# A change to a kernel

A Trainium2 kernel in Tile. Each change is traced through the code before it is run; then its result is given, and at the end why.

## The inputs

From the reference program:

~~~python
D_MODEL = 1024
BATCH = 1
SEQ = 256
DEPTH = 1
HEAD_DIM = 64
DSA_GROUPS = ((128, 1), (512, 4), (2048, 16))
DSA_HEADS_PER_GROUP = 4
DSA_HEADS = DSA_HEADS_PER_GROUP * len(DSA_GROUPS)
MOBA_HEADS = 8
MOBA_BLOCK = 256
MOBA_TOPK = 3
MOBA_Q_CHUNK = 64
D_FF = ((8 * D_MODEL // 3 + 127) // 128) * 128
DSA_WIDTH = DSA_HEADS * HEAD_DIM
MOBA_WIDTH = MOBA_HEADS * HEAD_DIM
DSA_OUT = DSA_HEADS_PER_GROUP * HEAD_DIM
IN_WIDTH = 3 * DSA_WIDTH + 3 * MOBA_WIDTH + 2 * D_MODEL
EPS = 1e-6
NEG = -1e30
f32 = jnp.float32
MLA_HEADS = 8
MLA_NOPE_DIM = 64
MLA_ROPE_DIM = 32
MLA_QK_DIM = MLA_NOPE_DIM + MLA_ROPE_DIM
MLA_V_DIM = 64
MLA_WIDTH = MLA_HEADS * MLA_V_DIM
MLA_Q_RANK = 384
MLA_KV_RANK = 256
ROPE_THETA = 10000.0
Q_BLOCK = 128
GLA_HEADS = 4
GLA_DV = D_MODEL // 2
GLA_DK = GLA_DV // 2
GLA_HEAD_K = GLA_DK // GLA_HEADS
GLA_HEAD_V = GLA_DV // GLA_HEADS
GLA_GATE_RANK = 16
GLA_GATE_TAU = 16.0
GLA_CHUNK = 64
D_FF_2 = -(-8 * D_MODEL // (3 * 256)) * 256
def setup_inputs(seed=0):
    out = dict(first_inputs(seed))
    for name, value in second_inputs(seed + 1).items():
        if name != "x":
            out[name + "_2"] = value
    return out
def setup_inputs(seed=0):
    import zlib
    import numpy as np
    out = dict(_drawn_inputs(seed))
    spreads = {}
    factors = {'norm_ffn1': 4.603,
     'norm_mix': 5.305,
     'norm_ffn2': 5.871,
     'ln_mix_2': 3.692,
     'mla_norm_cq_2': 8.0,
     'mla_norm_ckv_2': 8.0,
     'gla_b_gate_2': 4.179,
     'gla_norm_2': 8.0,
     'ln_ffn_2': 12.385,
     'final_norm_2': 8.064}
    for name, (base, spread) in spreads.items():
        noise = np.random.default_rng([zlib.crc32(name.encode()), seed]).standard_normal(out[name].shape)
        drawn = base * np.exp(spread * noise) if base else spread * noise
        out[name] = __import__('jax').numpy.asarray(drawn.astype(out[name].dtype))
    for name, factor in factors.items():
        out[name] = (out[name] * factor).astype(out[name].dtype)
    return out
~~~

## The kernel

This version passes the check below. Parts that the changes do not touch are left out, as marked.

~~~python
import math
from contextlib import ExitStack
import numpy as np
import concourse.bass as bass
import concourse.tile as tile
from concourse import mybir
from concourse._compat import with_exitstack
import concourse._compat as _compat
def _warn_once_fixed(msg, *args, **kwargs):
    kwargs.pop("level", None)
_compat.warn_once_per_call_stack = _warn_once_fixed
_compat.log.warn_once_per_call_stack = _warn_once_fixed
# ... lines 13 to 21 left out
OP = mybir.AluOpType
AX = mybir.AxisListType
P = 128
S = 256
D = 1024
DFF = 2816
BIG = 1e30
EPS = 1e-6
RAW_BUFS = 4
HL_BUFS = 10
HL_LAG = 2
SLOTS = 34
# ... lines 34 to 48 stand in the diff
         "b": (6.283203125, -1.7814338207244873e-05, -3.4824552130885422e-09)}
INV_FREQ = (1.0, 0.5623413324356079, 0.3162277638912201, 0.17782793939113617, 0.10000000149011612,
            0.05623412877321243, 0.03162277862429619, 0.017782794311642647, 0.009999999776482582,
            0.005623413249850273, 0.003162277862429619, 0.0017782794311642647,
            0.0010000000474974513, 0.000562341301701963, 0.0003162277862429619,
            0.00017782794020604342)
class WeightStream:
    def __init__(self, nc, raw_pool, hl_pool):
        self.nc, self.raw_pool, self.hl_pool = nc, raw_pool, hl_pool
        self.raws, self.subs, self.index = [], [], {}
        self.raw_tile, self.split_tile = {}, {}
        self.ndma = self.nsplit = self.ndone = 0
        self.hold = False
    def add(self, key, w, k0, nk, c0, ncol, kbase=0, raw=2048):
        per = 1
        while per * 2 * ncol <= 1024:
            per *= 2
        chunk = max(per, raw // (per * ncol) * per)
        for r0 in range(0, nk, chunk):
            rn = min(chunk, nk - r0)
            self.raws.append((w, k0 + r0, rn, c0, ncol))
            for s0 in range(r0, r0 + rn, per):
                n = min(per, r0 + rn - s0)
                for k in range(n):
                    self.index[key, kbase + s0 + k] = (len(self.subs), k)
                self.subs.append((len(self.raws) - 1, s0 - r0, n, s0 + n == r0 + rn))
    def pump(self, upto=None):
        while True:
# ... lines 77 to 87 left out
    def _dma(self, i):
        w, k0, nk, c0, ncol = self.raws[i]
        t = self.raw_pool.tile([P, nk, ncol], F32, name=f"wr{i}", tag="wr", bufs=RAW_BUFS)
        src = w[k0 * P:(k0 + nk) * P, c0:c0 + ncol].rearrange("(a p) c -> p a c", p=P)
        self.nc.sync.dma_start(t, src)
        self.raw_tile[i] = t
    def _split(self, i):
# ... lines 95 to 99 left out
        self.nc.scalar.activation(hi, raw, AF.Copy)
        self.nc.vector.tensor_tensor(lo, raw, hi.bitcast(F32), op=OP.subtract)
        self.split_tile[i] = (hi, lo)
        if last:
            del self.raw_tile[r]
# ... lines 105 to 108 left out
    def free(self, key, k):
        i, j = self.index[key, k]
        if j == self.subs[i][2] - 1:
            assert i == self.ndone, (key, k, i, self.ndone)
            del self.split_tile[i]
# ... lines 114 to 122 left out
def tile_hybrid_mla_gla(ctx: ExitStack, tc: tile.TileContext, a, out, stop=None):
    nc = tc.nc
    consts = ctx.enter_context(tc.tile_pool(name="consts", bufs=1))
# ... lines 126 to 135 left out
    def slot(shape, dt=F32):
        return slots.tile(shape, dt, name=nm("s"), tag="s", bufs=SLOTS)
    def tiny(n, dt=F32):
        return small.tile([P, n], dt, name=nm("t"), tag="t", bufs=24, padded_shape=[P, 16])
    def bank(tag):
        return psum.tile([P, 512], F32, name=nm("p"), tag=tag,
                         bufs={"gu": 3, "acc": 5}[tag])
    def mm3(acc, xh, xl, wh, wl, start, stop):
        nc.tensor.matmul(acc, xh, wh, start=start, stop=False)
        nc.tensor.matmul(acc, xh, wl, start=False, stop=False)
        nc.tensor.matmul(acc, xl, wh, start=False, stop=stop)
    ws = WeightStream(nc, raw_pool, hl_pool)
    w = {k: (v[0] if len(v.shape) == 3 else v) for k, v in a.items()}
    FFC = [(c, min(512, DFF - c)) for c in range(0, DFF, 512)]
    def plan_ffn(g, u, d, first=False):
        nchunk = len(FFC)
        def down(c):
            c0, wd = FFC[c]
            ws.add(d, w[d], c0 // P, wd // P, 0, D, c0 // P)
        for c, (c0, wd) in enumerate(FFC):
            for m in (g, u):
                if first and c == 0 and m == g:
                    for k, n in ((0, 2), (2, 2), (4, 4)):
                        ws.add((m, c), w[m], k, n, c0, wd, k)
                else:
                    ws.add((m, c), w[m], 0, 8, c0, wd)
# ... lines 162 to 164 left out
    def plan_a(name, c0, wd):
        ws.add((name, c0), w[name], 0, w[name].shape[0] // P, c0, wd)
    def plan_rows(name):
        ws.add(name, w[name], 0, w[name].shape[0] // P, 0, w[name].shape[1])
    def plan_halves(*names):
        for name in names:
            for n in range(2):
                ws.add((name, n), w[name], 0, w[name].shape[0] // P, n * 512, 512)
    plan_ffn("ffn1_gate", "ffn1_up", "ffn1_down", True)
    QA, KA, VA, QB, KB, VB, GA = 0, 768, 1536, 2304, 2816, 3328, 3840
    for c0, wd in ((VA, 512), (VB, 512), (VA + 512, 256),
                   (QB, 512), (KB, 512), (QA, 512), (QA + 512, 256), (KA, 512), (KA + 512, 256),
                   (GA, 512), (GA + 512, 512), (GA + 1024, 512), (GA + 1536, 512)):
        plan_a("w_in", c0, wd)
# ... lines 179 to 182 left out
    for c0, wd in ((CQ, 384), (GV, 512), (GLR, 272), (GLR + 272, 256), (GQK, 512),
                   (CKV, 288)):
        plan_a("w_in_2", c0, wd)
# ... lines 186 to 188 left out
    for c0, wd in ((GA2, 512), (GA2 + 512, 512), (GA2 + 1024, 512), (GA2 + 1536, 512)):
        plan_a("w_in_2", c0, wd)
    plan_halves("gla_w_o_2", "mla_w_o_2")
    plan_rows("w_out_2")
    plan_ffn("ffn_w_gate_2", "ffn_w_up_2", "ffn_w_down_2")
    x = [consts.tile([P, D], F32, name=f"x{t}") for t in range(2)]
    GROWS = [("norm_ffn1", 8), ("norm_mix", 8), ("norm_ffn2", 8), ("norm_final", 8), ("ln_mix_2", 8),
             ("ln_ffn_2", 8), ("mla_norm_cq_2", 3), ("mla_norm_ckv_2", 2), ("gla_norm_2", 1),
             ("gla_b_gate_2", 2)]
    grow = consts.tile([P, P], F32, name="grow")
    nc.scalar.preload_act_table_set("silu_and_others")
    dist_i = consts.tile([P, P], I32, name="dist_i")
    nc.gpsimd.iota(dist_i, pattern=[[-1, P]], base=0, channel_multiplier=1)
    ident = consts.tile([P, P], F32, name="ident")
# ... lines 203 to 208 stand in the diff
            a[name].rearrange("(r c) -> r c", c=P)
        (nc.scalar if r == 0 else nc.gpsimd).dma_start(grow[r:r + n, :], src)
        goff[name] = r
        r += n
    NG = r
    for n in range(2):
        nc.sync.dma_start(x[0][:, n * 512:(n + 1) * 512], a["x"][0, 0:P, n * 512:(n + 1) * 512])
    ws.pump(0)
    posi = consts.tile([P, 2], I32, name="posi")
    nc.gpsimd.dma_start(posi, a["positions_2"].rearrange("o (t p) -> p (o t)", p=P))
    wg2 = consts.tile([16, S], F32, name="wg2")
    nc.gpsimd.dma_start(wg2, w["gla_w_gate2_2"])
    gain0 = consts.tile([P, 8], F32, name="gain0")
    gains = consts.tile([P, NG], F32, name="gains")
    def load_gains(dst, n):
        p = bank("acc")
        nc.tensor.transpose(p[:, 0:n], grow[0:n, :], ident[0:n, 0:n])
        nc.vector.tensor_copy(dst, p[:, 0:n])
    def rstd_of(ss, n, width=1):
        ms, r = tiny(width), tiny(width)
        nc.gpsimd.tensor_scalar(ms, ss, 1.0 / n, EPS, op0=OP.mult, op1=OP.add)
        nc.gpsimd.tensor_tensor(r, ms, mhalf[:, 0:width], op=OP.pow)
        return r
    def norm_stat(xt, n):
        junk = [slot([P, 512]) for _ in range((n + 511) // 512)]
        ss = tiny(2)
        if n <= 512:
            nc.scalar.activation(junk[0][:, :n], xt, AF.Square, accum_out=ss[:, 0:1])
            return rstd_of(ss[:, 0:1], n)
        for h in range(2):
            nc.scalar.activation(junk[h], xt[:, h * 512:(h + 1) * 512], AF.Square,
                                 accum_out=ss[:, h:h + 1])
        tot = tiny(1)
        nc.gpsimd.tensor_tensor(tot, ss[:, 0:1], ss[:, 1:2], op=OP.add)
        return rstd_of(tot, n)
    class FT:
        def __init__(self, nk):
            self.hi = [slot([P, 2, S], F32R) for _ in range((nk + 1) // 2)]
            self.lo = [slot([P, 2, S], F32R) for _ in range((nk + 1) // 2)]
        def h(self, k, t=None):
            v = self.hi[k // 2][:, k % 2, :]
            return v if t is None else v[:, t * P:(t + 1) * P]
        def l(self, k, t=None):
            v = self.lo[k // 2][:, k % 2, :]
            return v if t is None else v[:, t * P:(t + 1) * P]
    def put(parts, pump=None):
        srcs = []
        for ft, k0, n, t, p, gain in parts:
            src = p[:, :n * P].rearrange("p (a c) -> p a c", c=P)
            if gain is not None:
                g = slot([P, n, P])
                nc.vector.tensor_tensor(g, src, gain.unsqueeze(2).to_broadcast([P, n, P]), op=OP.mult)
                src = g
            srcs.append(src)
        for i, ((ft, k0, n, t, p, gain), src) in enumerate(zip(parts, srcs)):
            prs = [(src[:, j:min(n, j + 2), :], ft.hi[(k0 + j) // 2], ft.lo[(k0 + j) // 2], min(2, n - j))
                   for j in range(0, n, 2)]
            for s_, h_, l_, m in prs:
                nc.scalar.activation(h_[:, 0:m, t * P:(t + 1) * P], s_[:, 0:m, :], AF.Copy)
            for s_, h_, l_, m in prs:
                nc.vector.tensor_tensor(l_[:, 0:m, t * P:(t + 1) * P], s_[:, 0:m, :],
                                        h_[:, 0:m, t * P:(t + 1) * P].bitcast(F32), op=OP.subtract)
            if pump:
                ws.pump(pump[i])
    def xpose(ft, t, src, gain, tag, pump=None):
        parts = []
        for half in range(2):
            p = bank(tag)
            for j in range(4):
                c = (half * 4 + j) * P
                nc.tensor.transpose(p[:, j * P:(j + 1) * P], src[:, c:c + P], ident)
            parts.append((ft, half * 4, 4, t, p, gain[:, half * 4:half * 4 + 4]))
        put(parts, pump)
    def ffn(g, u, d, xT, rstd, pend, finish, startup=False, mid=None):
# ... lines 283 to 285 left out
        def evac_g(c, t, p):
            s_ = slot([P, 512])
            nc.scalar.activation(s_[:, :FFC[c][1]], p[:, :FFC[c][1]], AF.Silu, scale=rstd[t])
            h[c, t] = s_
        def evac_u(c, t, p):
            s_ = h[c, t]
            wd = FFC[c][1]
            nc.vector.scalar_tensor_tensor(s_[:, :wd], p[:, :wd], rstd[t], s_[:, :wd],
                                           op0=OP.mult, op1=OP.mult)
        def part(m, c, t, p, ks):
            wd = FFC[c][1]
            for k in ks:
                wh, wl = ws.get((m, c), k)
                mm3(p[:, :wd], xT.h(k, t), xT.l(k, t), wh, wl, k == 0, k == 7)
        def trans(c, t):
            if c not in hT:
                hT[c] = FT(FFC[c][1] // P)
            p = bank("acc")
            n = FFC[c][1] // P
            for j in range(n):
                nc.tensor.transpose(p[:, j * P:(j + 1) * P], h[c, t][:, j * P:(j + 1) * P], ident)
            put([(hT[c], 0, n, t, p, None)])
            del h[c, t]
        acc = [[None, None], [None, None]]
        def down(c, t, k, ns=(0, 1)):
            wh, wl = ws.get(d, k)
            kk = k - FFC[c][0] // P
            for n in ns:
                if acc[t][n] is None:
                    acc[t][n] = bank("acc")
                cs = slice(n * 512, (n + 1) * 512)
# ... lines 317 to 321 left out
        if startup:
            for m in (g, u):
                ps_ = [bank("gu"), bank("gu")]
                for k0 in range(0, 8, 2):
                    for t in range(2):
# ... lines 327 to 329 left out
                        if k0 == 6:
                            (evac_g if m == g else evac_u)(0, t, ps_[t])
                    free(m, 0, range(k0, k0 + 2))
        else:
            for t in range(2):
                for m in (g, u):
                    p = bank("gu")
# ... lines 337 to 343 left out
        for c in range(1, nch):
# ... lines 345 to 347 left out
            for m in (g, u):
                ps_ = [bank("gu"), bank("gu")]
                for k0 in range(0, 8, nk):
                    ks = range(k0, k0 + nk)
                    for t in range(2):
                        part(m, c, t, ps_[t], ks)
                        if k0 + nk == 8:
                            (evac_g if m == g else evac_u)(c, t, ps_[t])
                    free(m, c, ks)
                    if nk == 2 and m == g and k0 in (2, 6):
                        trans(c - 1, k0 // 4)
                if nk == 4:
                    trans(c - 1, 0 if m == g else 1)
# ... lines 361 to 366 left out
        ka = list(range(FFC[c - 1][0] // P, FFC[c][0] // P))
        kb = list(range(FFC[c][0] // P, DFF // P))
        for i, k in enumerate(ka):
            down(c - 1, 0, k)
            if i in (0, 2):
                trans(c, i // 2)
        for k in kb:
            down(c, 0, k)
        nx = finish(0, acc[0], (0, 1))
        for n in range(2):
            for i, k in enumerate(ka + kb):
                cc = c - 1 if i < len(ka) else c
                if n and i == len(ka):
# ... lines 380 to 390 left out
    def run_all(gen):
        for _ in gen:
            pass
    def weave(main, side, period):
        at, due = 0, period
        for n in main:
            at += n
            while at >= due:
                due += period * (next(side, None) or 1)
    def gemm_a(name, c0, wd, xT, evac):
        ps_ = [bank("gu"), bank("gu")]
        for k0 in range(0, 8, 2):
            for t in range(2):
                for k in (k0, k0 + 1):
                    wh, wl = ws.get((name, c0), k)
                    mm3(ps_[t][:, :wd], xT.h(k, t), xT.l(k, t), wh, wl, k == 0, k == 7)
                if t:
                    ws.free((name, c0), k0)
                    ws.free((name, c0), k0 + 1)
                if k0 == 6:
                    evac(t, ps_[t])
                yield 6 * wd
    def gemm_b(name, c0, wd, xT, evac):
        for i in range(wd // P):
            if i % 2 == 0:
                p = bank("gu")
            ap = p[:, (i % 2) * S:(i % 2 + 1) * S]
            cs = slice(i * P, (i + 1) * P)
            for k in range(8):
                wh, wl = ws.get((name, c0), k)
# ... lines 421 to 423 left out
                if i == wd // P - 1:
                    ws.free((name, c0), k)
                if k == 7 and i % 2:
                    evac(i // 2, p)
                if k % 4 == 3:
                    yield 12 * S
    def rows_bcast(rstd):
        r = slot([P, S])
        b = [slot([P, P]) for _ in range(2)]
        for t in range(2):
            nc.gpsimd.tensor_copy(b[t], rstd[t].to_broadcast([P, P]))
        def go():
            p = bank("acc")
            for t in range(2):
                nc.tensor.transpose(p[:, t * P:(t + 1) * P], b[t], ident)
# ... lines 439 to 488 stand in the diff
        nc.gpsimd.iota(di[:, P:384], pattern=[[-1, S]], base=P, channel_multiplier=1)
        df = slot([P, 384])
        nc.vector.tensor_copy(df, di)
        mask = consts.tile([P, 384], F32, name="d_mask")
        nc.vector.tensor_scalar(mask, df, 0.0, BIG, op0=OP.is_lt, op1=OP.mult)
        causal = consts.tile([P, 384], F32, name="d_causal")
        nc.vector.tensor_tensor(causal, df, mask, op=OP.add)
        res = []
        for gi, (window, dil) in enumerate(((128, 1), (512, 4), (2048, 16))):
            d = consts.tile([P, 384], F32, name=f"d_g{gi}")
            inv = slot([P, 384])
            if dil == 1:
                nc.vector.tensor_scalar(inv, df, float(window), BIG, op0=OP.is_gt, op1=OP.mult)
            else:
                m = slot([P, 384], I32)
                nc.vector.tensor_scalar(m, di, dil - 1, None, op0=OP.bitwise_and)
                nc.vector.tensor_scalar(inv, m, 0.0, BIG, op0=OP.is_gt, op1=OP.mult)
# ... lines 506 to 518 stand in the diff
            nc.tensor.transpose(p[:, j * P:(j + 1) * P], src[:, j * P:(j + 1) * P], ident)
        put([(ft, k0, n, t, p, gain)])
    st = {"xT": None, "rstd": [None, None]}
    def gain_of(name):
        return gains[:, goff[name]:goff[name] + 8]
    def new_xT(t):
        if t == 0:
            st["xT"], st["rstd"] = FT(8), [None, None]
    half_sums = {}
    def half_stat(t, ns):
        if t not in half_sums:
            half_sums[t] = tiny(2)
        ss = half_sums[t]
        for n in ns:
            nc.scalar.activation(slot([P, 512]), x[t][:, n * 512:(n + 1) * 512], AF.Square,
                                 accum_out=ss[:, n:n + 1])
        if 1 in ns:
            del half_sums[t]
            tot = tiny(1)
            nc.gpsimd.tensor_tensor(tot, ss[:, 0:1], ss[:, 1:2], op=OP.add)
            return rstd_of(tot, D)
    def resid(t, acc, scale, ns):
        for n in ns:
            xs = x[t][:, n * 512:(n + 1) * 512]
            if scale == 1.0:
                nc.vector.tensor_tensor(xs, acc[n], xs, op=OP.add)
            else:
                nc.vector.scalar_tensor_tensor(xs, acc[n], scale, xs, op0=OP.mult, op1=OP.add)
# ... lines 547 to 549 left out
    def gemm_first(chunks, xT, pend):
        for t in range(2):
            for i, (name, c0, wd, evac) in enumerate(chunks):
                p = bank("gu")
                for k in range(8):
                    if t == 0 and i == 1 and k == 4:
                        pend()
                    wh, wl = ws.get((name, c0), k)
                    mm3(p[:, :wd], xT.h(k, t), xT.l(k, t), wh, wl, k == 0, k == 7)
                    if t == 1:
                        ws.free((name, c0), k)
                evac(t, p)
    def scaled(dst, p, r):
        nc.scalar.activation(dst, p, AF.Copy, scale=r)
    def chain(*gens):
        for g in gens:
            yield from g
    class Gates:
        def __init__(self):
            self.g = [[[slot([P, 512]) for n in range(2)] for t in range(2)] for m in range(2)]
            self.raw, self.on = [], False
        def put(self, i, t, p, r):
            g_ = self.g[i // 2][t][i % 2]
            if self.on:
                nc.scalar.activation(g_, p, AF.Sigmoid, scale=r)
            else:
                scaled(g_, p, r)
                self.raw.append(g_)
        def turn(self):
            self.on = True
            for g_ in self.raw:
                nc.scalar.activation(g_, g_, AF.Sigmoid)
    def merge(gates, pairs, wout, nxt, side, period):
        mT = FT(8)
        g = gates.g
        def trans(t, n):
            trans_rows(mT, 4 * n, t, g[0][t][n], 4, "gu")
        def up(j, t, n):
            name, yT, nk, m = pairs[j]
            p = bank("gu")
            for k in range(nk):
                wh, wl = ws.get((name, n), k)
                mm3(p, yT.h(k, t), yT.l(k, t), wh, wl, k == 0, k == nk - 1)
                if t:
                    ws.free((name, n), k)
            nc.vector.tensor_tensor(g[m][t][n], p, g[m][t][n], op=OP.mult)
            if j:
                nc.vector.tensor_tensor(g[0][t][n], g[0][t][n], g[1][t][n], op=OP.add)
        def first():
            for n in range(2):
                for t in range(2):
                    up(0, t, n)
                    yield 3 * 512 * pairs[0][2]
        while not gates.on:
            next(side)
        weave(first(), side, period)
# ... lines 606 to 616 stand in the diff
            for k in range(8):
                wh, wl = ws.get(wout, k)
# ... lines 619 to 626 stand in the diff
                    ws.free(wout, k)
                    if k == 2 and nx:
                        nx()
            nx = nxt(t, acc)
        ws.resume()
        return nx
    def mixer1(xT, rstd, pend, nxt):
        va = [[slot([P, 512]), slot([P, 256])] for t in range(2)]
        vb = [slot([P, 512]) for t in range(2)]
        gemm_first((("w_in", VA, 512, lambda t, p: scaled(va[t][0], p, rstd[t])),
                    ("w_in", VB, 512, lambda t, p: scaled(vb[t], p, rstd[t]))), xT, pend)
        R, bc_go = rows_bcast(rstd)
        run_all(gemm_a("w_in", VA + 512, 256, xT, lambda t, p: scaled(va[t][1], p[:, :256], rstd[t])))
        bc_go()
        Rb = R.unsqueeze(1).to_broadcast([P, 2, S])
        def qk(n, scale):
            tiles = [slot([P, 2, S]) for _ in range(n)]
            def evac(i, p):
                src = p.rearrange("p (a c) -> p a c", c=S)
                if scale:
                    nc.vector.scalar_tensor_tensor(tiles[i], src, scale, Rb, op0=OP.mult, op1=OP.mult)
                else:
                    nc.vector.tensor_tensor(tiles[i], src, Rb, op=OP.mult)
            def get(h):
                return tiles[h // 4][(h % 2) * 64:(h % 2) * 64 + 64, (h // 2) % 2, :]
            return evac, get
        eq, qb = qk(2, -0.125)
        run_all(gemm_b("w_in", QB, 512, xT, eq))
        ek, kb = qk(2, None)
# ... lines 656 to 699 stand in the diff
            return lambda i, p: e(i + n, p)
        def main1():
            yield from gemm_b("w_in", QA, 512, xT, eqa)
            yield from gemm_b("w_in", QA + 512, 256, xT, off(eqa, 2))
            yield from gemm_b("w_in", KA, 512, xT, eka)
            yield from gemm_b("w_in", KA + 512, 256, xT, off(eka, 2))
        gt = Gates()
        side = chain(moba(), dsa())
        weave(main1(), side, PER1)
        def main2():
            for i in range(4):
                yield from gemm_a("w_in", GA + 512 * i, 512, xT, lambda t, p: gt.put(i, t, p, rstd[t]))
        weave(main2(), side, PER2)
        return merge(gt, (("w_up_b", ybT, 4, 1), ("w_up_a", yaT, 2, 0)), "w_out", nxt, side, PER4)
    def rope_tables():
        c = RANGE
        iv = consts.tile([P, 16], F32, name="iv")
        for i, v in enumerate(INV_FREQ):
            nc.vector.memset(iv[:, i:i + 1], v)
        pf = consts.tile([P, 2], F32, name="posf")
        nc.vector.tensor_copy(pf, posi)
        def new():
            return consts.tile([P, 32], F32, name=nm("rp"))
        V = nc.vector
        def rint(dst, src, scale):
            V.tensor_scalar(dst, src, scale, MAGIC, op0=OP.mult, op1=OP.add)
            V.tensor_scalar(dst, dst, -MAGIC, None, op0=OP.add)
        def minus(r, src, k):
            V.scalar_tensor_tensor(r, src, -k, r, op0=OP.mult, op1=OP.add)
        r, n1, na, nb, n2, q = (new() for _ in range(6))
        for t in range(2):
            V.tensor_scalar(r[:, t * 16:(t + 1) * 16], iv, pf[:, t:t + 1], None, op0=OP.mult)
        rint(n1, r, 1.0 / (8192 * math.pi))
        rint(na, n1, 1.0 / 512)
        V.tensor_scalar(na, na, 512.0, None, op0=OP.mult)
        V.tensor_tensor(nb, n1, na, op=OP.subtract)
        minus(r, na, c["a"][0])
        minus(r, nb, c["a"][0])
        V.scalar_tensor_tensor(q, n1, -c["a"][1], r, op0=OP.mult, op1=OP.add)
# ... lines 739 to 743 left out
        V.tensor_scalar(q, n1, c["a"][3], None, op0=OP.mult)
# ... lines 745 to 747 left out
        V.tensor_tensor(r, r, q, op=OP.subtract)
        V.tensor_scalar(q, r, PI_IN, 2 * math.pi, op0=OP.is_gt, op1=OP.mult)
        V.tensor_tensor(r, r, q, op=OP.subtract)
        V.tensor_scalar(q, r, -PI_IN, 2 * math.pi, op0=OP.is_lt, op1=OP.mult)
        V.tensor_tensor(r, r, q, op=OP.add)
        V.scalar_tensor_tensor(q, r, -1.0, r, op0=OP.mult, op1=OP.max)
        V.tensor_scalar(q, q, -1.0, math.pi / 2, op0=OP.mult, op1=OP.add)
        cc = consts.tile([P, 2, 32], F32, name="rope_c")
        sn = consts.tile([P, 2, 32], F32, name="rope_s")
        r3, q3 = (v.rearrange("p (t c) -> p t c", c=16) for v in (r, q))
        for h in range(2):
            nc.scalar.activation(cc[:, :, h * 16:(h + 1) * 16], q3, AF.Sin)
            nc.scalar.activation(sn[:, :, h * 16:(h + 1) * 16], r3, AF.Sin, scale=(-1.0, 1.0)[h])
        return cc, sn
    def rope(v, t, n):
        cc, sn = tables
        cb = cc[:, t, :].unsqueeze(1).to_broadcast([P, n, 32])
        u1, u2 = slot([P, n, 32]), slot([P, n, 32])
        G = nc.gpsimd
        G.tensor_tensor(u1, v, cb, op=OP.mult)
        for h in range(2):
            o_, i_ = slice(h * 16, h * 16 + 16), slice(16 - h * 16, 32 - h * 16)
            G.tensor_tensor(u2[:, :, o_], v[:, :, i_],
                            sn[:, t, o_].unsqueeze(1).to_broadcast([P, n, 16]), op=OP.mult)
        G.tensor_tensor(v, u1, u2, op=OP.add)
    def gla_consts():
# ... lines 774 to 779 left out
        xf, up = slot([P, P]), slot([P, P])
        nc.vector.tensor_copy(xf, xx)
        nc.vector.tensor_scalar(up, dist_i, 0.0, None, op0=OP.is_lt)
        nc.vector.tensor_tensor(xf, xf, up, op=OP.mult)
        masks = {}
        for b in (2, 4, 8, 16, 32, 64, 128):
            m = consts.tile([P, P], U8, name=f"lm{b}")
# ... lines 787 to 789 left out
        for b in (64, 128):
            k = consts.tile([P, S], F32, name=f"keep{b}")
# ... lines 792 to 795 left out
    def mixer2(xT, rstd, pend, nxt):
        cq = [slot([P, 384]) for _ in range(2)]
        ckv = [slot([P, 288]) for _ in range(2)]
        glr = [tiny(16) for _ in range(2)]
        og = [slot([P, 512]) for _ in range(2)]
        def ev_lr(t, p):
            scaled(glr[t], p[:, :16], rstd[t])
            nc.scalar.activation(og[t][:, 0:256], p[:, 16:272], AF.Silu, scale=rstd[t])
        def ev_og(t, p):
            nc.scalar.activation(og[t][:, 256:512], p[:, :256], AF.Silu, scale=rstd[t])
        gv = [slot([P, 512]) for _ in range(2)]
# ... lines 807 to 809 left out
        Rb = R.unsqueeze(1).to_broadcast([P, 2, S])
# ... lines 811 to 813 left out
        gqk = [slot([P, 2, S]) for _ in range(2)]
        def ev_qk(i, p):
            src = p.rearrange("p (a c) -> p a c", c=S)
            nc.vector.scalar_tensor_tensor(gqk[i], src, (0.125, 1.0)[i], Rb, op0=OP.mult, op1=OP.mult)
        qt = [[slot([P, 4, 96]) for _ in range(2)] for _ in range(2)]
        kt = [[slot([P, 4, 96]) for _ in range(2)] for _ in range(2)]
        vm = [slot([P, 8, 64]) for _ in range(2)]
        qT = [slot([P, 2, S]) for _ in range(4)]
        kT = [slot([P, 2, S]) for _ in range(4)]
        def small_gemm(key, yT, nk, cs, evac, last):
            for t in range(2):
                p = bank("gu")
# ... lines 826 to 832 left out
                yield 3 * nk * n
        def mla_proj():
            yield from gemm_b("w_in_2", GQK, 512, xT, ev_qk)
            ready.add("gqk")
            for t in range(2):
                rq[t] = norm_stat(cq[t], 384)
                trans_rows(cqT, 0, t, cq[t], 3, gain=gains[:, goff["mla_norm_cq_2"]:][:, 0:3])
            yield from gemm_a("w_in_2", CKV, 288, xT, lambda t, p: scaled(ckv[t], p[:, :288], rstd[t]))
            for t in range(2):
                rkv[t] = norm_stat(ckv[t][:, 0:256], 256)
                rope(ckv[t][:, 256:288].unsqueeze(1), t, 1)
            for c in range(2):
# ... lines 845 to 847 left out
                yield from small_gemm(("mla_w_uq_2", 384 * c), cqT, 3, slice(0, 384), ev_q, True)
                trans_rows(ckvT, 0, c, ckv[c], 2, gain=gains[:, goff["mla_norm_ckv_2"]:][:, 0:2])
            for c in range(2):
                def ev_kv(t, p):
# ... lines 852 to 854 left out
                    nc.gpsimd.tensor_copy(kt[t][c][:, :, 64:96],
                                          ckv[t][:, 256:288].unsqueeze(1).to_broadcast([P, 4, 32]))
                yield from small_gemm("mla_w_ukv_2", ckvT, 2, slice(c * 512, (c + 1) * 512), ev_kv, c == 1)
        def mla_heads():
            while "mla" not in ready:
                yield
            for c in range(2):
                for src, dst, sc in ((qt, qT, -(96.0 ** -0.5)), (kt, kT, None)):
                    for t in range(2):
                        p = bank("acc")
                        for h in range(4):
                            nc.tensor.transpose(p[0:96, h * P:(h + 1) * P], src[t][c][:, h, :], ident)
                        for h2 in range(2):
                            d_ = dst[2 * c + h2][0:96, :, t * P:(t + 1) * P]
                            s_ = p[0:96, h2 * 256:(h2 + 1) * 256].rearrange("p (a c) -> p a c", c=P)
                            if sc:
                                nc.vector.tensor_scalar(d_, s_, sc, None, op0=OP.mult)
                            else:
# ... lines 873 to 890 stand in the diff
            bc_go()
            yield
            gT = slot([16, S])
            p = bank("acc")
            for t in range(2):
                nc.tensor.transpose(p[0:16, t * P:(t + 1) * P], glr[t], ident)
            nc.vector.tensor_copy(gT, p[0:16, 0:S])
            while "og" not in ready:
                yield
            nc.scalar.preload_act_table_set("natural_log_exp_and_others")
            yield
            p = bank("acc")
            for ct in range(2):
                nc.tensor.matmul(p[:, ct * S:(ct + 1) * S], wg2[:, ct * P:(ct + 1) * P], gT,
                                 start=True, stop=True)
            ab, mn = slot([P, 2, S]), slot([P, 2, S])
            for ct in range(2):
                b = gains[:, goff["gla_b_gate_2"] + ct:goff["gla_b_gate_2"] + ct + 1]
                z = p[:, ct * S:(ct + 1) * S]
                nc.scalar.activation(ab[:, ct, :], z, AF.Abs, bias=b)
                nc.vector.tensor_scalar(mn[:, ct, :], z, b, 0.0, op0=OP.add, op1=OP.min)
            nc.scalar.activation(ab, ab, AF.Exp, scale=-1.0)
            nc.scalar.activation(ab, ab, AF.Ln, bias=1.0)
            nc.vector.tensor_tensor(mn, mn, ab, op=OP.subtract)
            bc = {}
            for b in (128, 64):
                bc[b] = slot([P, 2, S])
                for ct in range(2):
                    nc.vector.tensor_tensor_scan(bc[b][:, ct, :], keep[b], mn[:, ct, :], 0.0,
                                                 op0=OP.mult, op1=OP.add)
            yield Y1
            gq, gk = gqk
            A = [slot([P, 2, 2, P]) for _ in range(2)]
            A01 = [slot([P, 2, P]) for _ in range(2)]
            levels = [1, 2, 4, 8, 16, 32, 64, 128, 256]
            X, E = {1: (gk, gq)}, {}
            def blk(v, b):
                return v.rearrange("p a (n b) -> p (a n) b", b=b)
            def dist(b):
                hb, n = b // 2, 512 // b
                E[b] = slot([P, 2, S])
                s3 = blk(bc[128 if b >= 128 else 64], b)
                c = hb if b == S else b
                nc.vector.tensor_tensor(blk(E[b], b)[:, :, 0:c], s3[:, :, 0:c],
                                        s3[:, :, hb - 1:hb].to_broadcast([P, n, c]), op=OP.subtract)
            def decay(b):
                hb, e3 = b // 2, blk(E[b], b)
                src = blk(bc[128], b) if b == S else e3
                nc.scalar.activation(e3[:, :, hb:b], src[:, :, hb:b], AF.Exp, scale=1.0 / 16)
                nc.scalar.activation(e3[:, :, 0:hb], e3[:, :, 0:hb], AF.Exp, scale=-1.0 / 16)
            def decayed(b):
                hb, e3 = b // 2, blk(E.pop(b), b)
                x_ = slot([P, 2, S])
                x3 = blk(x_, b)
                nc.vector.tensor_tensor(x3[:, :, 0:hb], blk(gk, b)[:, :, 0:hb], e3[:, :, 0:hb], op=OP.mult)
                nc.vector.tensor_tensor(x3[:, :, hb:b], blk(gq, b)[:, :, hb:b], e3[:, :, hb:b], op=OP.mult)
                X[b] = (x_, x_)
            def level_mm(X, Y, r, tiles):
                p = bank("acc").rearrange("p (h t c) -> p h t c", t=2, c=P)
                rs = slice(r * 64, r * 64 + 64)
                for h in range(2):
                    for n, (jt, it) in enumerate(tiles):
                        nc.tensor.matmul(p[:, h, n, :], X[rs, h, jt * P:(jt + 1) * P],
# ... lines 954 to 957 left out
            def take_level(b, ps_):
                for r, p in enumerate(ps_):
                    if b == S:
                        nc.vector.tensor_copy(A01[r], p[:, :, 0, :])
                    elif b == 1:
                        nc.vector.tensor_tensor(flat(A[r]), flat(p),
                                                ident.unsqueeze(1).to_broadcast([P, 4, P]), op=OP.mult)
                    else:
                        nc.vector.copy_predicated(flat(A[r]),
                                                  lmask[b].unsqueeze(1).to_broadcast([P, 4, P]), flat(p))
            n, ps_ = len(levels), {}
            for i in range(-2, n + 1):
                while i == 0 and "gqk" not in ready:
                    yield
                if 0 <= i < n:
                    b = levels[i]
                    tiles = ((0, 1),) if b == S else ((0, 0), (1, 1))
                    ps_[i] = [level_mm(*X[b], r, tiles) for r in range(2)]
                    del X[b]
# ... lines 977 to 980 left out
                if i >= 1:
                    take_level(levels[i - 1], ps_.pop(i - 1))
                if 1 <= i + 3 < n:
                    dist(levels[i + 3])
                yield YG if i < n else Y2
            o = [bank("acc"), bank("acc")]
            for h in range(4):
                c = slice(h * P, (h + 1) * P)
# ... lines 989 to 992 left out
            ys = []
            for t in range(2):
                ss = tiny(4)
                junk = slot([P, 512])
                for h in range(4):
                    c = slice(h * P, (h + 1) * P)
# ... lines 999 to 1022 left out
        gt = Gates()
# ... lines 1024 to 1039 left out
        def f(t, acc, ns=(0, 1)):
# ... lines 1041 to 1068 left out
    d_mask, d_causal, d_dsa = dist
# ... lines 1070 to 1136 left out
~~~

## The check

Each version is built for the chip and then run in the instruction-level simulator with its race detector on. The run must end, and the outputs must be finite and agree with the reference within bounds. A version can fail by a data race, a semaphore race, a deadlock, NaN or inf, wrong values, a read of memory that it has not written, or a refusal by the build. The simulator fills memory that was never written with NaN and refuses most reads of bytes that still belong to an earlier tile. Tile gives a tile its slot at its first write; tiles of one tag take their slots in the order in which the code first writes them, while other ready work may be reordered; a deadlock over slots is found when the kernel is built. The race detector takes semaphore waits and drains, with what follows from them, as order. Queue order serves between TensorE's matmuls and transposes, except in the row-tile case below; on another engine it does not order a compute instruction's write after an earlier compute instruction's read, whatever the distance. It also counts as data races, when nothing orders them, two engines on one PSUM bank and 32-partition quadrant, reads included; two matmuls from different row tiles of one tiling mode into one bank and quadrant; and two Pool instructions in which different Q7 cores both read or both write the same 16 partitions, the cores being counted from each operand's start partition. A wait on an engine's compute instruction covers its earlier compute instructions. Most reads of SBUF or PSUM bytes last written under another tensor's name are refused, padding included.

## Change 1, to the kernel above

~~~diff
--- before.py
+++ after.py
@@ -34,15 +34,20 @@
 PER1 = 4600
 PER2 = 4600
 PER3 = 4300
+LAG1 = 2
+LAG2 = 4
+LAG3 = 2
+KA1 = 0
+KA2 = 1
 PER4 = 4600
-PER5 = 4600
-Y1 = 4
+PER5 = 5000
+Y1 = 1
 Y2 = 1
-Y3 = 4
+Y3 = 5
 Y4 = 2
 Y5 = 2
 Y6 = 2
-YG = 1.2
+YG = 1.3
 MAGIC = 12582912.0
 PI_IN = 3.1415925
 RANGE = {"a": (25736.0, -0.072967529296875, -1.4264136552810669e-05, 1.0195435606874526e-09),
@@ -203,6 +208,8 @@
     nc.vector.tensor_scalar(ident, dist_i, 0.0, None, op0=OP.is_equal)
     mhalf = consts.tile([P, 8], F32, name="mhalf")
     nc.vector.memset(mhalf, -0.5)
+    mone = consts.tile([P, 4], F32, name="mone")
+    nc.vector.memset(mone, -1.0)
     goff, r = {}, 0
     for name, n in GROWS:
         src = a[name].rearrange("o (r c) -> (o r) c", c=P) if len(a[name].shape) == 2 else \
@@ -439,50 +446,97 @@
             nc.scalar.activation(r, p[:, 0:S], AF.Copy)
         return r, go
     SPAN = ((0, P), (P, 3 * P))
-    def attention(heads, qT, kT, v, y, lsum, bias_of, group, lag):
-        n = len(heads)
-        sc, pt, mn = {}, {}, {}
-        for step in range(n + lag + 1):
-            i = step
-            if i < n:
-                h = heads[i]
-                b = bias_of(h)
-                p = bank("acc")
-                q, k = qT(h), kT(h)
-                nc.tensor.matmul(p[:, 0:P], q[:, 0:P], k[:, 0:P], start=True, stop=True)
-                nc.tensor.matmul(p[:, P:3 * P], q[:, P:S], k, start=True, stop=True)
-            i = step - 1
-            if 0 <= i < n and i % group == group - 1:
-                for j in range(i - group + 1, i + 1):
+    def attention(pairs, qT, kT, v, out, bias_of, group, lag, after_exp=None):
+        n = len(pairs)
+        sc, pt, mn, y = {}, {}, {}, [None]
+        def scores(i):
+            p = [bank("acc"), bank("acc")]
+            for t, (b0, b1) in enumerate(SPAN):
+                for a_, h in enumerate(pairs[i]):
+                    nc.tensor.matmul(p[a_][:, b0:b1], qT(h)[:, t * P:(t + 1) * P], kT(h)[:, 0:b1 - b0],
+                                     start=True, stop=True)
+            return p
+        def minima(i, ps_):
+            b = [bias_of(h) for h in pairs[i]]
+            sc[i], m = [slot([P, 384]) for _ in range(2)], tiny(4)
+            for t, (b0, b1) in enumerate(SPAN):
+                for a_ in range(2):
+                    c = slice(2 * a_ + t, 2 * a_ + t + 1)
+                    init = 3e38 if i % group == 0 else mn[i // group][:, c]
+                    nc.vector.tensor_tensor_reduce(sc[i][a_][:, b0:b1], ps_[a_][:, b0:b1], b[a_][:, b0:b1],
+                                                   1.0, init, OP.add, OP.min, m[:, c])
+            mn[i // group] = m
+        def softmax(g):
+            l, m = tiny(4 * group), mn.pop(g)
+            for j in range(group):
+                for a_ in range(2):
                     for t, (b0, b1) in enumerate(SPAN):
-                        nc.scalar.activation(sc[j][:, b0:b1], sc[j][:, b0:b1], AF.Exp,
-                                             bias=mn[i // group][t], scale=-1.0, accum_out=lsum(t, j))
-            i = step
-            if i < n:
-                s_ = slot([P, 384])
-                sc[i] = s_
-                m = [tiny(1), tiny(1)]
-                for t, (b0, b1) in enumerate(SPAN):
-                    init = 3e38 if i % group == 0 else mn[i // group][t]
-                    nc.vector.tensor_tensor_reduce(s_[:, b0:b1], p[:, b0:b1], b[:, b0:b1], 1.0, init,
-                                                   OP.add, OP.min, m[t])
-                mn[i // group] = m
-            i = step - lag
-            if 0 <= i < n:
+                        c = 2 * a_ + t
+                        s_ = sc[g * group + j][a_][:, b0:b1]
+                        nc.scalar.activation(s_, s_, AF.Exp, bias=m[:, c:c + 1], scale=-1.0,
+                                             accum_out=l[:, 4 * j + c:4 * j + c + 1])
+            for j in range(1, group):
+                nc.gpsimd.tensor_tensor(l[:, 0:4], l[:, 0:4], l[:, 4 * j:4 * j + 4], op=OP.add)
+            r = tiny(4)
+            nc.gpsimd.tensor_tensor(r, l[:, 0:4], mone, op=OP.pow)
+            for j in range(group):
+                for a_ in range(2):
+                    for t, (b0, b1) in enumerate(SPAN):
+                        c = 2 * a_ + t
+                        s_ = sc[g * group + j][a_][:, b0:b1]
+                        nc.gpsimd.tensor_scalar(s_, s_, r[:, c:c + 1], None, op0=OP.mult)
+        def turned(i):
+            pt[i] = []
+            for a_ in range(2):
                 p = bank("acc")
                 for j in range(3):
-                    nc.tensor.transpose(p[:, j * P:(j + 1) * P], sc[i][:, j * P:(j + 1) * P], ident)
-                pt[i] = slot([P, 384])
-                nc.scalar.activation(pt[i], p[:, 0:384], AF.Copy)
-                del sc[i]
-            i = step - lag - 1
+                    nc.tensor.transpose(p[:, j * P:(j + 1) * P], sc[i][a_][:, j * P:(j + 1) * P], ident)
+                e = slot([P, 384])
+                nc.scalar.activation(e, p[:, 0:384], AF.Copy)
+                pt[i].append(e)
+            del sc[i]
+        def values(g):
+            if g % 2 == 0:
+                y[0] = bank("acc")
+            c0 = g % 2 * S
+            for i in range(g * group, (g + 1) * group):
+                st, sp = i == g * group, i == (g + 1) * group - 1
+                for t in range(2):
+                    for a_, h in enumerate(pairs[i]):
+                        nc.tensor.matmul(y[0][a_ * 64:a_ * 64 + 64, c0 + t * P:c0 + S], v(h, t),
+                                         pt[i][a_][:, t * S:S + t * P], start=st and t == 0,
+                                         stop=sp and t == 1)
+                del pt[i]
+            ys = y[0][:, c0:c0 + S]
+            nc.scalar.activation(out.h(g), ys, AF.Copy)
+            nc.vector.tensor_tensor(out.l(g), ys, out.h(g).bitcast(F32), op=OP.subtract)
+            if g % 2:
+                y[0] = None
+        for step in range(n + lag + 1):
+            i, some = step - 1, False
+            ps_ = None
+            if step < n:
+                ps_, some = scores(step), True
+            if 0 <= i < n and i % group == group - 1:
+                softmax(i // group)
+                some = True
+                if i == n - 1 and after_exp:
+                    after_exp()
+            if step < n:
+                minima(step, ps_)
+            del ps_
+            if some:
+                yield
+            i, some = step - lag, False
             if 0 <= i < n:
-                h, e = heads[i], pt.pop(i)
-                st, sp = i % group == 0, i % group == group - 1
-                nc.tensor.matmul(y(0, h), e[:, 0:P], v(h, 0), start=st, stop=sp)
-                nc.tensor.matmul(y(1, h), e[:, P:2 * P], v(h, 0), start=st, stop=False)
-                nc.tensor.matmul(y(1, h), e[:, 2 * P:384], v(h, 1), start=False, stop=sp)
-            yield
+                turned(i)
+                some = True
+            i -= 1
+            if 0 <= i < n and i % group == group - 1:
+                values(i // group)
+                some = True
+            if some:
+                yield
     def build_dist():
         di = slot([P, 384], I32)
         nc.gpsimd.iota(di[:, 0:P], pattern=[[-1, P]], base=0, channel_multiplier=1)
@@ -506,13 +560,6 @@
             nc.vector.tensor_tensor(d, causal, inv, op=OP.add)
             res.append(d)
         return mask, causal, res
-    def norm_y(y, lsum, nh, wd):
-        rl = tiny(nh)
-        nc.vector.reciprocal(rl, lsum)
-        o = slot([P, nh, wd])
-        nc.vector.tensor_tensor(o, y.rearrange("p (h d) -> p h d", d=wd),
-                                rl.unsqueeze(2).to_broadcast([P, nh, wd]), op=OP.mult)
-        return o.rearrange("p h d -> p (h d)")
     def trans_rows(ft, k0, t, src, n, tag="acc", gain=None):
         p = bank(tag)
         for j in range(n):
@@ -606,11 +653,10 @@
         run_all(side)
         up(1, 0, 0)
         up(1, 1, 0)
+        up(1, 0, 1)
         trans(0, 0)
-        up(1, 0, 1)
+        up(1, 1, 1)
         trans(1, 0)
-        up(1, 1, 1)
-        trans(0, 1)
         nx = None
         for t in range(2):
             acc = [bank("acc"), bank("acc")]
@@ -619,8 +665,8 @@
                 for n in range(2):
                     cs = slice(n * 512, (n + 1) * 512)
                     mm3(acc[n], mT.h(k, t), mT.l(k, t), wh[:, cs], wl[:, cs], k == 0, k == 7)
-                if t == 0 and k == 2:
-                    trans(1, 1)
+                if t == 0 and k in (KA1, KA2):
+                    trans(int(k == KA2), 1)
                 if t == 1:
                     if k == 4:
                         ws.pause()
@@ -656,44 +702,22 @@
         run_all(gemm_b("w_in", KB, 512, xT, ek))
         ybT, yaT = FT(4), FT(2)
         def moba():
-            y = [bank("acc"), bank("acc")]
-            ls = [tiny(8), tiny(8)]
             def bias_of(h):
                 b = slot([P, 384])
                 nc.gpsimd.tensor_scalar(b, d_causal, float(np.float32(2.0) ** np.float32(-(h + 1.0))),
                                         None, op0=OP.mult)
                 return b
-            yield from attention(list(range(8)), qb, kb, lambda h, t: vb[t][:, h * 64:h * 64 + 64],
-                                 lambda t, h: y[t][:, h * 64:h * 64 + 64],
-                                 lambda t, i: ls[t][:, i:i + 1], bias_of, 1, 2)
-            o = [norm_y(y[t], ls[t], 8, 64) for t in range(2)]
-            yield Y4
-            for t in range(2):
-                trans_rows(ybT, 0, t, o[t], 4)
-                yield
+            yield from attention([(h, h + 1) for h in range(0, 8, 2)], qb, kb,
+                                 lambda h, t: vb[t][:, h * 64:h * 64 + 64], ybT, bias_of, 1, LAG1)
         def dsa():
-            y = [bank("acc"), bank("acc")]
-            ls = [tiny(12), tiny(12)]
             def bias_of(h):
                 b = slot([P, 384])
                 sl = float(np.float32(2.0) ** np.float32(-8.0 * (h + 1.0) / 12))
                 nc.gpsimd.tensor_scalar(b, d_dsa[h // 4], sl, None, op0=OP.mult)
                 return b
-            order = [j + 4 * g for j in range(4) for g in range(3)]
-            yield from attention(order, qa, ka,
+            yield from attention([(j + 4 * g, j + 4 * g + 1) for j in (0, 2) for g in range(3)], qa, ka,
                                  lambda h, t: va[t][h // 8][:, (h % 8) * 64:(h % 8) * 64 + 64],
-                                 lambda t, h: y[t][:, (h % 4) * 64:(h % 4) * 64 + 64],
-                                 lambda t, i: ls[t][:, i:i + 1], bias_of, 3, 4)
-            gt.turn()
-            o = []
-            for t in range(2):
-                l4 = tiny(4)
-                nc.vector.tensor_reduce(l4, ls[t].rearrange("p (a b) -> p a b", b=3), axis=AX.X, op=OP.add)
-                o.append(norm_y(y[t][:, 0:256], l4, 4, 64))
-            yield Y6
-            for t in range(2):
-                trans_rows(yaT, 0, t, o[t], 2)
-                yield
+                                 yaT, bias_of, 3, LAG2, gt.turn)
         eqa, qa = qk(3, -0.125)
         eka, ka = qk(3, None)
         def off(e, n):
@@ -873,18 +897,9 @@
                                 nc.scalar.activation(d_, s_, AF.Copy)
                         yield
         def mla():
-            y = [bank("acc"), bank("acc")]
-            ls = [tiny(8), tiny(8)]
-            yield from attention(list(range(8)), lambda h: qT[h // 2][0:96, h % 2, :],
+            yield from attention([(h, h + 1) for h in range(0, 8, 2)], lambda h: qT[h // 2][0:96, h % 2, :],
                                  lambda h: kT[h // 2][0:96, h % 2, :], lambda h, t: vm[t][:, h, :],
-                                 lambda t, h: y[t][:, h * 64:h * 64 + 64],
-                                 lambda t, i: ls[t][:, i:i + 1], lambda h: d_mask, 1, 2)
-            gt.turn()
-            o = [norm_y(y[t], ls[t], 8, 64) for t in range(2)]
-            yield Y5
-            for t in range(2):
-                trans_rows(yaT, 0, t, o[t], 4)
-                yield
+                                 yaT, lambda h: d_mask, 1, LAG3, gt.turn)
         ready = set()
         yaT, ybT = FT(4), FT(4)
         def gla():
~~~

### Trace

1. Hunks in order.
 - Constants: LAG1=2, LAG2=4, LAG3=2, KA1=0, KA2=1; PER5, Y1, Y3, YG retuned; PER1 stays 4600.
 - `mone`, a [P,4] const, memset to -1.
 - `attention` rewritten over head pairs: two "acc" banks of scores, two slots per pair, tiny(4) minima, P scaled before the transpose, and a `y` bank written transposed and copied into `out.h(g)`/`out.l(g)`.
 - `norm_y` removed.
 - `merge`: order of `up`/`trans` changed; `trans(0,1)` and `trans(1,1)` move to k=0 and k=1.
 - `moba`, `dsa`, `mla` call the new form; their tail yields (Y4, Y6, Y5) and `trans_rows` are gone.

2. `mone`. The memset precedes any use. `nc.gpsimd.tensor_tensor(r, l[:, 0:4], mone, op=OP.pow)` takes three SBUF operands of width 4. A group's sum includes exp(0), because the minimum is shared, so l is about 1 or more and 1/l is finite.

3. `scores`, i=0, heads 0 and 1. `get(h)` gives partitions 0:64 for the even head and 64:128 for the odd one, so there are two row tiles. The PSUM page of the Trainium skill makes writes from two row tiles of one tiling mode into one bank and quadrant a collision when nothing orders them. Do they share one? `p = [bank("acc"), bank("acc")]` is indexed by `a_`, so each row tile has its own bank. The widths are 0:128 from 128 keys and 128:384 from 256 keys, as before. MLA uses 96 rows for both heads.

4. `minima`. `m` has columns 2a+t. For i%group==0 the init is 3e38, else the previous tile's same column. DSA pairs 0, 1, 2 chain and `softmax(0)` pops the last. `softmax` at step 3 runs before `minima(3)`, which begins a new group. The inputs are one PSUM operand and one SBUF bias.

5. `softmax`, group 3: l has 12 columns, `4*j+c` reaches 11, and columns 4:8 and 8:12 are added into 0:4. That equals the old reduction over three groups. tiny is padded to 16, so it fits.

6. `values`. The transposed blocks are (q0,k0), (q1,k0), (q1,k1). t=0 takes columns 0:256 into c0..c0+256; t=1 takes 256:384 into c0+128..c0+256. Lengths agree. `start` is set at t=0 of the first pair for each 64-partition half. Does the second half's start wipe the first's bits? They lie on quadrants 0-1 and 2-3, and clearing is per bank and quadrant, so no. For odd g the start clears bits over columns 0:256 too, but that group has already ended and its data stay. The DSA output for g=0 is slots 0,1 and for g=1 slots 2,3, matching FT(2); MoBA and MLA fill FT(4) with g=0..3.

7. PSUM "acc" count: y 1, two score banks freed after `minima`, and two banks in turn in `turned`. That is at most three live at once for one attention, out of five.

8. `merge`. `trans(0,1)` reads g[0][0][1], written by `up(1,0,1)` earlier; `trans(1,1)` follows `up(1,1,1)`. mT.h(4,0) is read at k=4, after k=0's call. Both closed by order.

9. Interleaving in `mixer1`. The removed tail of `moba` carried `yield Y4` and two more yields. Did these keep `dsa` behind `main1`? First the main side: `gemm_b` yields 12*256 = 3072 at k=3 and k=7. QA has 4+2 trips, giving 12 yields; KA likewise gives 12. Total 24, at = 73728. Side call j happens at 4600*j while each yield is bare.

10. Old schedule: n=8, lag 2 gave 11 yields, then call 12 yielded 4, so call 13 came at 73600 and call 14 would need 78200, past the end of `main1`. DSA therefore began only after all K tiles existed.

11. New `moba`, n=4, LAG1=2, steps 0..6. Step 0: one yield (1). Step 1: one (2). Step 2: scores (3), turned(0) (4). Step 3: (5), turned(1) with values(0) (6). Step 4: softmax(3) (7), turned(2) with values(1) (8). Step 5: only turned(3) with values(2) (9). Step 6: values(3) (10). Call 11 falls through `chain` into `dsa` at step 0.

12. Call 11 is due at 50600. After main yield 16, at = 49152; after yield 17, 52224, so it runs there. K tiles: KA trip i=0 owns yields 13,14 and i=1 owns 15,16, with `evac(i // 2, p)` before yield 16. ka tile 0 is written. DSA pair 0 is heads (0,1), `tiles[h // 4]` = tile 0. Legal.

13. Call 12 is due at 55200; yield 18 gives at = 55296, so it runs there. In `dsa`, after step 0's yield, `i = step - lag` = -4, nothing to do and `some` False, so there is no second yield; step 1 calls `scores(1)`. The pair list `(j + 4 * g, ...) for j in (0, 2) for g in range(3)` gives pair 1 = (4,5), so `kT(4)` is tile 1. Who has written ka tile 1? Its evacuation is at KA trip i=3, just before yield 20. Trip i=2 has only just finished at yield 18. Nothing has written it.

14. Is there a guard? `dsa` has no `while ... not in ready` as `mla_heads` has, and `main1` is stepped only by `weave`. Lines 421-423 are left out, but the yield lines of `gemm_b` are printed. qa tile 1 was complete at yield 8, so only K is at fault. Call 13 is due at 59800 and runs at yield 20 (61440), just after tile 1's evacuation; it reaches pair 2, heads (8,9), ka tile 2, written only at yield 24. That is a second read ahead of its writer.

15. What follows? The matmul `kT(h)[:, 0:b1 - b0]` is traced before any write of that tile. Dependences are built from access history, so the later evacuation becomes a write after this read, not its source. The tile has no slot at that read, since slots come at first write. The outcome is a read of bytes nobody wrote.

16. MLA: the call's qT and kT are made in `mla_heads`; how it is sequenced with `mla` lies in omitted lines and is not judged.

17. Weighing: the arithmetic of the new attention holds, with its banks and row tiles. The premature start of DSA depends only on trace-time counting, so it is certain on every schedule and met at the first DSA group. Forecast: failure by reading ka tile 1 before it is written.

Verdict before the run: it reads memory that it has not written, or goes out of bounds (chance of passing: 7 in 100).

### Result

The version read memory that it had not written, or went out of bounds.

~~~text
RuntimeError: Attempt to read data for sbuf tensor s174_2170 (id: 369) accessed memory that's potentially conflicting with
  - s235_2513 (line 142, id: 427)
~~~

## Trying a fix

Step 13 found it: `s174_2170` is likely ka tile 1, and `s235_2513`, likely a transposed tile of `turned`, held the bytes when `scores(1)` read them. `dsa` needs a guard on the finished K tiles, which no retuned yield count guarantees; it covers tile 2 also.

~~~diff
--- before.py
+++ after.py
@@ -702,4 +702,5 @@
         run_all(gemm_b("w_in", KB, 512, xT, ek))
         ybT, yaT = FT(4), FT(2)
+        ready = set()
         def moba():
             def bias_of(h):
@@ -716,4 +717,6 @@
                 nc.gpsimd.tensor_scalar(b, d_dsa[h // 4], sl, None, op0=OP.mult)
                 return b
+            while "ka" not in ready:
+                yield
             yield from attention([(j + 4 * g, j + 4 * g + 1) for j in (0, 2) for g in range(3)], qa, ka,
                                  lambda h, t: va[t][h // 8][:, (h % 8) * 64:(h % 8) * 64 + 64],
@@ -728,4 +731,5 @@
             yield from gemm_b("w_in", KA, 512, xT, eka)
             yield from gemm_b("w_in", KA + 512, 256, xT, off(eka, 2))
+            ready.add("ka")
         gt = Gates()
         side = chain(moba(), dsa())
~~~

`ready` gains "ka" only after the last `gemm_b`, so every DSA score is traced after all Q and K writes. DSA then overlaps `main2`: its fullest point counted from printed lines is about 32 of 34 slots, with ten score tiles beside xT, va, ybT and the gates. Left-out tiles could exceed that, and `mla` in `mixer2`, whose sequencing is partly left out, was never reached. The pass is still the likelier outcome. Chance of passing: 80 in 100.

The patched version passed the check.

The run confirms that with `ready` the early read is gone; the patched version was not run on a chip. The patch cures the fault, at the price of overlap: pair 0 needs `ka` tile 0 alone, yet now waits for tile 2. "no retuned yield count guarantees" says too much: a count alone kept the order before the change. The tile names rest on left-out naming code, and the slot estimate is not proven.

## Why change 1 failed

The check decides it: it refuses most reads of memory that a version has not written, this matmul's among them, so a tile's write has to be traced before such a read. Before the change, 11 yields, `yield Y4` with `Y4 = 2` and two `trans_rows` yields put DSA's first call at 73600, run at the final yield. A chip would be harmed too: by the code the evacuation of `ka` tile 1 comes after this read, so the scores would come from stale bytes.

The trace in hindsight. The cause was reached by the right path; steps 11 to 13 decided it. Step 10 is false: "call 12 yielded 4, so call 13 came at 73600 and call 14 would need 78200". `Y4` is 2, so call 13 was due at 64400, call 14 at 69000, and call 15 at 73600 began DSA on yield 24; the K tiles were then complete, so its conclusion survives. Step 15's "a read of bytes nobody wrote" was narrower than the message, which names a possible conflict with another tile. Step 16 left the order of `mla` unjudged, since that rests on left-out lines; by the printed code `qT` and `kT` are created in `mixer2` and only filled in `mla_heads`.

To carry over. When a change alters the number or the values of the yields of a woven side generator, recount its calls against the main generator's writes. Check that every tile read by the next chained generator is already written, or guarded by an explicit flag.
